# Two-layer trunk combining RWKV, latent attention, gated merge and MLP

A Trainium2 kernel in Tile, and a series of changes to it. Each change is traced through the code, then its result is given.

The kernel runs `NL` = 2 layers over 512 tokens, with features on 128 partitions. Each layer computes RWKV projections, a chunked RWKV recurrence, latent attention, a gated merge and an MLP. The projection matmuls use operands split into `hi` and `lo` parts and accumulate three products in PSUM tiles of the tags `g`, `a`, `b` and `c`; ScalarE and VectorE evacuate them, and GpSimd takes some SBUF-only arithmetic. TensorE follows the program order through `tc.manual_schedule`, and `fill` inserts steps of the generator `others` between the dependent parts. Tile orders the other engines by the reads and writes of tiles, and each tag has a fixed number of slots.

## The inputs

The reference program's inputs, by name, type and shape:

~~~text
x: float32 [1, 512, 1024]
positions: int32 [1, 512]
attn_norm: float32 [2, 1024]
w_in: float32 [2, 1024, 5536]
mla_q_a_norm: float32 [2, 384]
mla_wq_b: float32 [2, 384, 768]
mla_kv_a_norm: float32 [2, 256]
mla_wkv_b: float32 [2, 256, 1024]
mla_q_norm: float32 [2, 96]
mla_k_norm: float32 [2, 96]
mla_w_o: float32 [2, 512, 1024]
rwkv_mu: float32 [2, 1024]
rwkv_w0: float32 [2, 256]
rwkv_w2: float32 [2, 64, 256]
rwkv_a0: float32 [2, 256]
rwkv_a2: float32 [2, 64, 256]
rwkv_g2: float32 [2, 128, 256]
rwkv_k_k: float32 [2, 256]
rwkv_k_a: float32 [2, 256]
rwkv_r_k: float32 [2, 4, 64]
rwkv_ln_w: float32 [2, 256]
rwkv_ln_b: float32 [2, 256]
rwkv_w_o: float32 [2, 256, 1024]
rwkv_v1: float32 [1, 1024, 32]
rwkv_v_mu: float32 [1, 32]
rwkv_v0: float32 [1, 256]
rwkv_v2: float32 [1, 32, 256]
conv_w: float32 [2, 3, 256]
conv_w_o: float32 [2, 256, 1024]
w_out: float32 [2, 1024, 1024]
mlp_norm: float32 [2, 1024]
w_up: float32 [2, 1024, 4096]
w_down: float32 [2, 4096, 1024]
~~~

## The kernel

This version passes the check below. Parts that the changes do not touch are left out, as marked.

~~~python
import math
import numpy as np
import concourse.bass as bass
from concourse import mybir
F32 = mybir.dt.float32
F32R = mybir.dt.float32r
BF16 = mybir.dt.bfloat16
I32 = mybir.dt.int32
AF = mybir.ActivationFunctionType
ALU = mybir.AluOpType
AX = mybir.AxisListType
PSUM = bass.MemoryType.PSUM
P = 128
T = 512
D = 1024
NL = 2
NB = T // P
KD = D // P
DFF = 4096
RW = 256
C = 64
EPS = 1e-6
GN_EPS = 64e-5
HD = 96
SM_SCALE = HD ** -0.5
DECAY_C = math.exp(-0.5)
FC = {"ss": 9, "pk": 16, "am": 42, "tri0": 6, "tri1": 10, "join0": 22, "join1": 9, "join2": 8, "in1": 9, "py": 2,
      "pS": 6, "pc": 9, "pg": 6, "end": 8, "k0": 8, "kT": 6, "q0": 38, "q1": 38, "qT": 10,
      "att": [8, 6, 4, 2]}
WARM = 9
RW_ORDER = [6, 2, 0, 4, 3, 1, 5, 7]
WW = 512
def _cols(w):
    k, n = w.shape
    return w.reshape(k // P, P, n).transpose(1, 0, 2).reshape(P, -1)
def _blocks(inp, l):
    w_in = inp["w_in"][l]
    g0, a0, r0, c0 = 0, 3072, 3744, 4768
# ... lines 39 to 78 left out
PC = {}
# ... lines 80 to 85 left out
NPC = _n
def _params(inp, l):
    a = np.zeros((P, NPC), np.float32)
    def put(name, v):
        v = v.reshape(-1, P).T
        a[:, PC[name]:PC[name] + v.shape[1]] = v
# ... lines 92 to 105 left out
def _small(inp, l):
    a = np.zeros((P, 3 * RW), np.float32)
    a[0:64, 0:RW] = inp["rwkv_w2"][l]
    a[64:128, 0:RW] = inp["rwkv_a2"][l]
    a[:, RW:2 * RW] = inp["rwkv_g2"][l]
    if l > 0:
        a[32:64, 2 * RW:3 * RW] = inp["rwkv_v2"][l - 1]
    return a
# ... lines 114 to 131 left out
def trunk(tc, w, wkv, wq, xin, pos, pp, sm, rg, out, sizes):
    nc = tc.nc
    mm = nc.tensor.matmul
    from contextlib import ExitStack, nullcontext
    es = ExitStack()
    const = es.enter_context(tc.tile_pool(name="const", bufs=1))
    sb = es.enter_context(tc.tile_pool(name="sb", bufs=1))
    tiny = es.enter_context(tc.tile_pool(name="tiny", bufs=4))
    ps = es.enter_context(tc.tile_pool(name="ps", bufs=1, space=PSUM))
    dram = es.enter_context(tc.tile_pool(name="dram", bufs=1, space=bass.MemoryType.DRAM))
    BUFS = {"xg": 16, "mix": 8, "prep": 10, "am": 1, "ar": 4, "inv": 9, "tok": 2, "raw": 3, "hl": 4, "z": 2,
            "mg": 11, "col": 7, "g": 2, "a": 2, "b": 2, "c": 2}
    cnt = [0]
    def tl(tag, shape=(P, T), dt=F32, bufs=None):
        cnt[0] += 1
        if tag in ("prep", "mg") and tuple(shape) == (P, T):
            return sb.tile([P, 520 if tag == "prep" else T + 2], dt, tag=tag, name=f"{tag}_{cnt[0]}", bufs=BUFS[tag])[:, 0:T]
        return sb.tile(list(shape), dt, tag=tag, name=f"{tag}_{cnt[0]}", bufs=bufs or BUFS[tag])
    def pt(tag, shape=(P, T)):
        cnt[0] += 1
        return ps.tile(list(shape), F32, tag="ps_" + tag, name=f"p{tag}_{cnt[0]}", bufs=BUFS[tag])
    def tn(n, dt=F32, tag="t16"):
        cnt[0] += 1
        return tiny.tile([P, n], dt, tag=tag, name=f"{tag}_{cnt[0]}", bufs=14)
    V, A, G = nc.vector, nc.scalar, nc.gpsimd
    ident = const.tile([P, P], F32, name="ident")
    G.memset(ident, 1.0)
    G.affine_select(out=ident, in_=ident, compare_op=ALU.is_equal, fill=0.0, base=0,
                    pattern=[[-1, P]], channel_multiplier=1)
    ones = const.tile([P, 2], F32, name="ones")
    V.memset(ones, 1.0)
    mhalf = const.tile([P, 1], F32, name="mhalf")
    V.memset(mhalf, -0.5)
    warm = const.tile([P, 2], F32, name="warm")
    A.activation(out=warm, in_=ones, func=AF.Exp)
    ppt = [const.tile([P, NPC], F32, name=f"pp{l}") for l in range(NL)]
    nc.sync.dma_start(out=ppt[0], in_=pp[0])
    pwarm = pt("c", (P, P))
    for _ in range(WARM):
        mm(pwarm, ident, ident, start=True, stop=True)
    V.tensor_copy(warm, pwarm[:, 0:2])
    wpos = [0, 0]
    ahead = []
    def chain(mms):
        for i, (dst, a, b) in enumerate(mms):
            ins = mm(dst, a, b, start=(i == 0), stop=(i == len(mms) - 1))
            if i:
                tc.keep_in_program_order(ins)
    def weights():
        return ahead.pop(0) if ahead else load_weights()
    def load_weights(pieces=1):
        i, off = wpos
# ... lines 184 to 194 left out
    def load_kq(src):
        n = src.shape[1]
        raw = tl("raw", (P, WW))[:, 0:n]
        nc.sync.dma_start(out=raw, in_=src)
        hi = tl("prep", (P, 520), F32R)[:, 0:n]
        lo = tl("kql", (P, WW), F32R, bufs=4)[:, 0:n]
        A.copy(hi, raw)
        V.tensor_tensor(out=lo, in0=raw, in1=hi, op=ALU.subtract)
        return hi, lo
    def gemm_steps(dst, wb, acts, off=0, step=P):
        n = len(acts)
        for k, (ah, al) in enumerate(acts):
            if wb is None:
                if k % 4 == 0:
                    hi, lo = weights()
                c0 = (k % 4) * P
            else:
                hi, lo = wb
                c0 = off + k * step
            mm(dst, hi[:, c0:c0 + P], ah, start=(k == 0), stop=False)
            yield
            mm(dst, hi[:, c0:c0 + P], al, start=False, stop=False)
            yield
            mm(dst, lo[:, c0:c0 + P], ah, start=False, stop=(k == n - 1))
            yield
    def run(steps, between=None):
        for i, _ in enumerate(steps):
            if between is not None and i % 2:
                next(between, None)
    def gemm(*args):
        run(gemm_steps(*args))
    last_split = []
    def split(tag, src, scale=None, tag_lo=None):
        hi = tl(tag, (P, T), F32R)
        lo = tl(tag_lo or tag, (P, T), F32R)
        if scale is None:
            A.copy(hi, src)
            V.tensor_tensor(out=lo, in0=src, in1=hi, op=ALU.subtract)
        else:
            last_split[:] = [
                A.activation(out=hi, in_=src, func=AF.Copy, scale=scale),
                V.scalar_tensor_tensor(out=lo, in0=src, scalar=scale, in1=hi, op0=ALU.mult, op1=ALU.subtract)]
        return hi, lo
    def rsqrt(v, n):
        y = tn(n)
        G.tensor_tensor(out=y, in0=v, in1=mhalf.to_broadcast([P, n]), op=ALU.pow)
        return y
    def token_ssq_steps(p4, acc):
        for b in range(NB):
            mm(p4[:, b:b + 1], acc[:, b * P:(b + 1) * P], ones[:, 0:1], start=(b == 0), stop=(b == NB - 1))
        yield
    def mean_rsqrt(p4, n, width):
        v = tn(width)
        V.tensor_scalar(out=v, in0=p4, scalar1=1.0 / n, scalar2=EPS, op0=ALU.mult, op1=ALU.add)
        return rsqrt(v, width)
    def spread(rs, dst, pst):
        pb = pt(pst)
        for b in range(NB):
            e = tl("tok", (P, 4, C)).rearrange("p a b -> p (a b)")[:, 0:P]
            V.tensor_copy(e, rs[:, b:b + 1].to_broadcast([P, P]))
            nc.tensor.transpose(pb[:, b * P:(b + 1) * P], e, ident)
        A.copy(dst, pb)
    def norm_in(xt, gcol):
        return [split("xg", xt[:, k], gcol[:, k:k + 1]) for k in range(KD)]
# ... lines 259 to 272 left out
        def steps():
            p4 = pt("c", (P, NB))
            for _ in token_ssq_steps(p4, acc):
                yield
            rs = mean_rsqrt(p4, D, NB)
            if squared:
                r2 = tn(NB)
                V.tensor_tensor(out=r2, in0=rs, in1=rs, op=ALU.mult)
                rs = r2
            spread_at.append(lambda: spread(rs, dst, "c"))
        return dst, steps(), lambda: spread_at[0]()
    xd = dram.tile([P, KD * T], F32, name="x_spill")
    zd = [dram.tile([P, KD * T], F32, name=f"z_spill{l}") for l in range(NL)]
    vd = dram.tile([P, 2 * T], F32, name="v_spill")
# ... lines 287 to 294 left out
    identb = const.tile([P, P], BF16, name="identb")
    V.tensor_copy(identb, ident)
    headsel = const.tile([P, 2], F32, name="headsel")
# ... lines 298 to 300 left out
    bones = const.tile([P, P], F32, name="bones")
# ... lines 302 to 304 left out
    tmpa = sb.tile([P, T], F32, tag="inv", name="tmpa", bufs=BUFS["inv"])
    tmpb = sb.tile([P, T], F32, tag="inv", name="tmpb", bufs=BUFS["inv"])
    amask = const.tile([P, 2, 2, C], BF16, name="amask")
# ... lines 308 to 313 left out
    x0 = const.tile([P, 16, 32], BF16, name="x0")
    id32 = tmpa[:, 0:32]
    V.tensor_reduce(out=id32, in_=ident.rearrange("p (q c) -> p c q", q=4), axis=AX.X, op=ALU.add)
    V.tensor_copy(tmpb.rearrange("p (j u) -> p j u", u=16), id32.unsqueeze(2).to_broadcast([P, 32, 16]))
    V.transpose(tmpa, tmpb)
    V.tensor_copy(x0.rearrange("p a b -> p (a b)"), tmpa)
    smask = const.tile([P, T], BF16, name="smask")
    V.memset(smask, 1.0)
    V.memset(smask.rearrange("p (c t) -> p c t", t=C)[:, :, 0:1], 0.0)
    cmask = const.tile([P, P], BF16, name="cmask")
    V.memset(cmask, 0.0)
    G.affine_select(out=cmask, in_=cmask, compare_op=ALU.is_ge, fill=-1e30, base=0,
                    pattern=[[-1, P]], channel_multiplier=1)
    pos_i = const.tile([P, NB], I32, name="pos_i")
    nc.sync.dma_start(out=pos_i, in_=pos)
    pos_f = const.tile([P, NB], F32, name="pos_f")
    V.tensor_copy(pos_f, pos_i)
    freq = const.tile([P, 16], F32, name="freq")
    fr = np.float32(10000.0) ** (-(np.arange(16, dtype=np.float32) * np.float32(2.0) / np.float32(32)))
    for i in range(16):
        G.memset(freq[:, i:i + 1], float(fr[i]))
    NR = NB * 16
    ang = tl("z")[:, 0:NB * 16].rearrange("p (a b) -> p a b", b=16)
    V.tensor_tensor(out=ang, in0=pos_f.unsqueeze(2).to_broadcast([P, NB, 16]),
                    in1=freq.unsqueeze(1).to_broadcast([P, NB, 16]), op=ALU.mult)
    af = ang.rearrange("p a b -> p (a b)")
    def rounded(dst, src):
        ti = tl("prep", (P, 520), I32)[:, 0:NR]
        V.tensor_copy(ti, src)
        V.tensor_copy(dst, ti)
    two_pi = 2.0 * math.pi
    parts, rest = [], two_pi
    for _ in range(4):
        e = math.floor(math.log2(rest)) - 11
        c_ = math.floor(rest / 2.0 ** e) * 2.0 ** e
        parts.append(c_)
        rest -= c_
    nh, nl, ta, r_ = (tl("prep")[:, 0:NR] for i in range(4))
    V.tensor_scalar(out=ta, in0=af, scalar1=1.0 / (two_pi * 4096), scalar2=None, op0=ALU.mult)
    rounded(nh, ta)
# ... lines 354 to 368 left out
    cos = const.tile([P, NB, 16], F32, name="cos")
    sin = const.tile([P, NB, 16], F32, name="sin")
    halfpi = const.tile([P, 1], F32, name="halfpi")
    V.memset(halfpi, math.pi / 2)
    V.tensor_scalar(out=ta, in0=r_, scalar1=-1.0, scalar2=None, op0=ALU.mult)
    V.tensor_tensor(out=ta, in0=ta, in1=r_, op=ALU.max)
    A.activation(out=sin.rearrange("p a b -> p (a b)"), in_=r_, func=AF.Sin)
    A.activation(out=cos.rearrange("p a b -> p (a b)"), in_=ta, func=AF.Sin, scale=-1.0, bias=halfpi)
    rgt = []
    drv = []
    for l in range(NL):
        a = ppt[l]
        if l:
            nc.sync.dma_start(out=a, in_=pp[l])
        c_ = const.tile([P, 64], F32, name=f"rg{l}")
        nc.sync.dma_start(out=c_, in_=rg[l, 0].partition_broadcast(P))
        rgt.append(c_)
        d_ = const.tile([P, 13], F32, name=f"drv{l}")
        for k_, n_ in enumerate(("w0", "a0", "v0", "k_a")):
            V.tensor_scalar(out=d_[:, 2 * k_:2 * k_ + 2], in0=a[:, PC[n_]:PC[n_] + 2], scalar1=0.5,
                            scalar2=None, op0=ALU.mult)
        V.tensor_scalar(out=d_[:, 8:10], in0=d_[:, 6:8], scalar1=-1.0, scalar2=1.0,
                        op0=ALU.mult, op1=ALU.add)
        V.tensor_scalar(out=d_[:, 11:13], in0=a[:, PC["k_k"]:PC["k_k"] + 2], scalar1=-1.0, scalar2=None, op0=ALU.mult)
        V.memset(d_[:, 10:11], 1.0)
        V.scalar_tensor_tensor(out=d_[0:64, 10:11], in0=a[0:64, PC["qn"]:PC["qn"] + 1], scalar=SM_SCALE,
                               in1=a[0:64, PC["kn"]:PC["kn"] + 1], op0=ALU.mult, op1=ALU.mult)
        V.tensor_scalar(out=c_[:, 0:32], in0=c_[:, 0:32], scalar1=SM_SCALE, scalar2=None, op0=ALU.mult)
        drv.append(d_)
    es.enter_context(tc.manual_schedule(engines={mybir.EngineType.PE}))
    for l in range(NL):
        pr, dv, rgl = ppt[l], drv[l], rgt[l]
        sl = tl("sm", (P, 3 * RW), bufs=1)
        nc.sync.dma_start(out=sl, in_=sm[l])
        def pcol(name, k=0, n=1):
            return pr[:, PC[name] + k:PC[name] + k + n]
        xg = norm_in(xt, pr[:, PC["attn"]:PC["attn"] + 8]) if l else xg0
        rstd, normed_steps, normed_spread = norm_scale(xt, False, None if l else last_split[0])
        mixed = {}
        def shifted(c, mu, dst):
            p0, p1 = dst.start_partition(), dst.start_partition() + dst.shape[0]
            G.tensor_tensor(out=dst, in0=c[p0:p1, 0:T], in1=c[p0:p1, 1:T + 1], op=ALU.subtract)
            V.scalar_tensor_tensor(out=dst, in0=dst, scalar=mu, in1=c[p0:p1, 1:T + 1],
                                   op0=ALU.mult, op1=ALU.add)
        def rwkv_gemm(pst="g", between=None):
            pg = pt(pst)
            run(gemm_steps(pg, None, xg), between)
            return pg
        def rwkv_cols(t, pg):
            c = tl("col", (P, T + 1))
            V.memset(c[:, 0:1], 0.0)
            with tc.high_priority():
                V.tensor_tensor(out=c[:, 1:T + 1], in0=pg, in1=rstd, op=ALU.mult)
            m_ = tl("mix")
            shifted(c, pcol("mu", t), m_)
            mixed[t] = m_
        pgs = []
        at = 2 if l else 3
        for i, pst in enumerate(("g", "g", "a", "b", "a")):
            pgs.append(rwkv_gemm(pst, normed_steps if i == at else None))
            if i == at:
                normed_spread()
        for t in RW_ORDER[:3]:
            rwkv_cols(t, pgs.pop(0))
        ext = tl("ext", (P, T + 1), bufs=1)
        V.memset(ext[0:64, 0:1], 0.0)
        V.tensor_tensor(out=ext[0:64, 1:T + 1], in0=pgs[0][0:64], in1=rstd[0:64], op=ALU.mult)
        rwkv_cols(RW_ORDER[3], pgs[1])
        for t in RW_ORDER[4:]:
            rwkv_cols(t, rwkv_gemm())
        craw, mg, oc = [], [], []
        ob = []
        def evacuated(pg, c):
            with tc.high_priority():
                V.tensor_tensor(out=c, in0=pg, in1=rstd, op=ALU.mult)
            return c
        def gate_steps(z):
            pz = pt("g")
            yield from gemm_steps(pz, None, xg)
            with tc.high_priority():
                V.tensor_tensor(out=z, in0=pz, in1=rstd, op=ALU.mult)
                A.activation(out=z, in_=z, func=AF.Tanh, scale=0.5)
        def branch_steps(z, wb, acts, off, step, dst):
            po = pt("g")
            yield from gemm_steps(po, wb, acts, off, step)
            with tc.high_priority():
                V.scalar_tensor_tensor(out=dst, in0=z, scalar=1.0, in1=po, op0=ALU.add, op1=ALU.mult)
        def independent():
# ... lines 457 to 498 left out
        others = independent()
        def fill(n):
            for _ in range(n):
                next(others, None)
        TW = tl("prep")
# ... lines 504 to 512 left out
        eC = const.tile([P, 2, 8], F32, name=f"eC{l}")
        def bct(t_):
            return t_.rearrange("p (b c t) -> p b c t", b=NB, t=C)
        pss = pt("c", (P, NB, 2, 2))
# ... lines 517 to 547 left out
        AM = tl("am", (P, 4, NB, 2, P))
        for j in range(2):
            lw, a_ = lws[j], as_[j]
            V.tensor_scalar(out=lw, in0=lw, scalar1=-DECAY_C / 2, scalar2=-DECAY_C / 2, op0=ALU.mult, op1=ALU.add)
            W_ = tl("prep")
            V.tensor_tensor_scan(out=W_, data0=smask, data1=lw, initial=0.0, op0=ALU.mult, op1=ALU.add)
            k2 = tl("prep")
            V.tensor_scalar(out=k2, in0=a_, scalar1=dv[:, 6 + j:7 + j], scalar2=dv[:, 8 + j:9 + j],
                            op0=ALU.mult, op1=ALU.add)
            V.tensor_tensor(out=k2, in0=k2, in1=kt[j], op=ALU.mult)
            V.tensor_scalar(out=a_, in0=a_, scalar1=-0.5, scalar2=-0.5, op0=ALU.mult, op1=ALU.add)
            eW = tl("prep", (P, 8, C + 1))
            V.memset(eW[:, :, 0:1], 1.0)
            A.activation(out=eW[:, :, 1:C + 1], in_=W_.rearrange("p (c t) -> p c t", t=C), func=AF.Exp)
            eN = W_
            A.activation(out=eN, in_=W_, func=AF.Exp, scale=-1.0)
            V.tensor_copy(eC[:, j, :], eW[:, :, C])
            ex = tl("prep").rearrange("p (b h c) -> p b h c", b=NB, h=2)
            V.tensor_copy(ex, rs16v[:, :, j, :].unsqueeze(3).to_broadcast([P, NB, 2, C]))
            fill(FC["pk"])
            pk = pt("c")
            for b in range(NB):
                nc.tensor.transpose(pk[:, b * P:(b + 1) * P], ex[:, b].rearrange("p h c -> p (h c)"), ident)
            kk = tl("prep")
            V.scalar_tensor_tensor(out=kk, in0=kt[j], scalar=dv[:, 11 + j:12 + j], in1=pk, op0=ALU.mult, op1=ALU.mult)
            ar = tl("ar", (P, NB, 4, C))
            bk = tl("ar", (P, NB, 4, C))
            V.tensor_tensor(out=ar[:, :, 1:3], in0=bct(kk), in1=eW[:, :, 0:C].rearrange("p (b c) t -> p b c t", b=NB),
                            op=ALU.mult)
            V.tensor_tensor(out=ar[:, :, 0:4:3], in0=bct(rt[j]),
                            in1=eW[:, :, 1:C + 1].rearrange("p (b c) t -> p b c t", b=NB), op=ALU.mult)
            V.tensor_tensor(out=kk, in0=kk, in1=a_, op=ALU.mult)
            V.tensor_tensor(out=bk[:, :, 1:3], in0=bct(kk), in1=bct(eN), op=ALU.mult)
            V.tensor_tensor(out=bk[:, :, 0:4:3], in0=bct(k2), in1=bct(eN), op=ALU.mult)
            AR.append(ar)
            BK.append(bk)
            fill(FC["am"])
            for bb in range(2):
                pqs = [pt("ab"[hp], (P, 2, 2, P)) for hp in range(2)]
                for b2 in range(2):
                    for p in range(2):
                        b = 2 * bb + b2
                        for hp in range(2):
                            hs = slice(hp * C, hp * C + C)
                            mm(pqs[hp][:, b2, p], bk[hs, b, 2 * p:2 * p + 2].rearrange("k s t -> k (s t)"),
                               ar[hs, b, 2 * p:2 * p + 2].rearrange("k s t -> k (s t)"), start=True, stop=True)
                for hp in range(2):
                    V.tensor_tensor(out=AM[:, 2 * j + hp, 2 * bb:2 * bb + 2], in0=pqs[hp],
                                    in1=amask.rearrange("p a b c -> p a (b c)").unsqueeze(1).to_broadcast([P, 2, 2, P]),
                                    op=ALU.mult)
            if l > 0:
                s_ = vg[j]
                vf = tl("prep")
                nc.sync.dma_start(out=vf, in_=vd[:, j * T:(j + 1) * T])
                V.tensor_scalar(out=s_, in0=s_, scalar1=0.5, scalar2=0.5, op0=ALU.mult, op1=ALU.add)
                V.tensor_tensor(out=vf, in0=vf, in1=vt[j], op=ALU.subtract)
                V.tensor_tensor(out=vf, in0=vf, in1=s_, op=ALU.mult)
                V.tensor_tensor(out=vt[j], in0=vt[j], in1=vf, op=ALU.add)
            else:
                nc.sync.dma_start(out=vd[:, j * T:(j + 1) * T], in_=vt[j])
            V.scalar_tensor_tensor(out=k2, in0=rt[j], scalar=pcol("r_k", j), in1=k2, op0=ALU.mult, op1=ALU.mult)
            pb = pt("c")
# ... lines 610 to 716 left out
        def chunk_outputs(c, uv, R_, yb):
            p, b = c % 2, c // 2
            yr = halves[p]
            py = pt("c", (P, RW))
            for h, hs in enumerate(hss):
                mm(py[yr, hs], AM[:, h, b, p, yr], uv[:, hs], start=True, stop=True)
            yf = yb.rearrange("p h c -> p (h c)")
            if c:
                V.tensor_tensor(out=yf[yr], in0=py[yr], in1=R_[yr], op=ALU.add)
            else:
                A.copy(yf[yr], py[yr])
        def group_norm(yb):
            mn = tn(4)
            V.tensor_reduce(out=mn, in_=yb, axis=AX.X, op=ALU.add)
            V.tensor_scalar(out=mn, in0=mn, scalar1=-1.0 / C, scalar2=None, op0=ALU.mult)
            V.tensor_tensor(out=yb, in0=yb, in1=mn.unsqueeze(2).to_broadcast([P, 4, C]), op=ALU.add)
            sq = tl("tok", (P, 4, C))
            A.activation(out=sq, in_=yb, func=AF.Square)
            vr = tn(4)
            V.tensor_reduce(out=vr, in_=sq, axis=AX.X, op=ALU.add)
            V.tensor_scalar(out=vr, in0=vr, scalar1=1.0 / C, scalar2=GN_EPS, op0=ALU.mult, op1=ALU.add)
            rs = rsqrt(vr, 4)
            V.tensor_tensor(out=yb, in0=yb, in1=rs.unsqueeze(2).to_broadcast([P, 4, C]), op=ALU.mult)
        def feature_major(b, yb):
            pq = pt("c", (P, 2, P))
            for j in range(2):
                nc.tensor.transpose(pq[:, j], yb[:, 2 * j:2 * j + 2].rearrange("p h c -> p (h c)"), ident)
            for j in range(2):
                V.tensor_scalar(out=yt[j][:, b * P:(b + 1) * P], in0=pq[:, j],
                                scalar1=pcol("ln_w", j), scalar2=pcol("ln_b", j), op0=ALU.mult, op1=ALU.add)
        codes = []
        def code_split(t):
            gcol = pcol("kva", t) if t < 2 else pcol("qa", t - 2)
            hi = tl("prep", (P, 520), F32R)[:, 0:T]
            A.activation(out=hi, in_=craw[t], func=AF.Copy, scale=gcol)
            lo = tl("col", (P, T + 1), F32R)[:, 0:T]
            V.scalar_tensor_tensor(out=lo, in0=craw[t], scalar=gcol, in1=hi, op0=ALU.mult, op1=ALU.subtract)
            codes.append((hi, lo))
# ... lines 755 to 760 left out
        for c in range(8):
# ... lines 762 to 764 left out
            if c:
# ... lines 766 to 768 left out
                R_ = tl("rr", (P, RW), bufs=2)
# ... lines 770 to 773 left out
                if p == 0:
                    group_norm(last[3])
                    normed_y.append((b - 1, last[3]))
            else:
                R_ = rv
            if p == 1 and b < 3:
                inputs = chunk_inputs(b + 1)
                next(inputs)
            pu = pt("a", (P, RW))
            for h, hs in enumerate(hss):
                mm(pu[rr, hs], Zf[h // 2][rr, (h % 2) * 4 + b], R_[rr, hs], start=True, stop=True)
            V.tensor_copy(uv[rr], pu[rr])
            if 1 <= c <= 5:
                code_split(c - 1)
            if p == 0:
                yb = tl("yb", (P, 4, C), bufs=2)
            last = c, uv, R_, yb
            if c == 7:
                break
            fill(FC["pS"])
            pS = pt("a", (P, 2, P))
            for j, js in enumerate(jss):
                mm(pS[:, j], bkt[:, js], uv[:, js], start=True, stop=True)
            eb = tl("ebd", (P, 2, P), bufs=1)
            G.tensor_tensor(out=eb, in0=bones.unsqueeze(1).to_broadcast([P, 2, P]),
                            in1=eC[:, :, c:c + 1].to_broadcast([P, 2, P]), op=ALU.mult)
            Sn = tl("st", (P, 2, P), bufs=2)
            if c:
                V.tensor_tensor(out=Sn, in0=pS, in1=S, op=ALU.add)
                V.tensor_tensor(out=Sn, in0=Sn, in1=eb, op=ALU.mult)
            else:
                V.tensor_tensor(out=Sn, in0=pS, in1=eb, op=ALU.mult)
            S = Sn
            if normed_y and p == 1:
                feature_major(*normed_y.pop(0))
            if p == 1 and b < 3:
                next(inputs)
            else:
                fill(FC["pc"])
        def rope(dst, src, c3, s3, n):
            t1 = tl("ta", (P, 4, 16), bufs=2)
            t2 = tl("ta", (P, 4, 16), bufs=2)
            x1, x2 = src[:, :, 0:16], src[:, :, 16:32]
            V.tensor_tensor(out=t1[:, 0:n], in0=x1, in1=c3, op=ALU.mult)
            G.tensor_tensor(out=t2[:, 0:n], in0=x2, in1=s3, op=ALU.mult)
            V.tensor_tensor(out=dst[:, :, 0:16], in0=t1[:, 0:n], in1=t2[:, 0:n], op=ALU.subtract)
            t1 = tl("ta", (P, 4, 16), bufs=2)
            t2 = tl("ta", (P, 4, 16), bufs=2)
            V.tensor_tensor(out=t1[:, 0:n], in0=x1, in1=s3, op=ALU.mult)
            G.tensor_tensor(out=t2[:, 0:n], in0=x2, in1=c3, op=ALU.mult)
            V.tensor_tensor(out=dst[:, :, 16:32], in0=t1[:, 0:n], in1=t2[:, 0:n], op=ALU.add)
        def shared_key():
# ... lines 826 to 829 left out
            V.tensor_copy(kpe, pq)
            kpr = tl("tok2", (P, NB, 32), bufs=1)
            sqp = tl("tok", (P, 4, C))[:, :, 0:32]
            A.activation(out=sqp, in_=kpe, func=AF.Square)
            sspe = tn(NB, tag="t16")
            V.tensor_reduce(out=sspe, in_=sqp, axis=AX.X, op=ALU.add)
            V.tensor_tensor(out=kpe, in0=kpe, in1=rgl[:, 32:64].unsqueeze(1).to_broadcast([P, NB, 32]), op=ALU.mult)
            rope(kpr, kpe, cos, sin, NB)
            return kpr, sspe
        kq1 = tl("am", (P, 8, T))
        kT, qT, Vm = [], [], []
        def heads_ssq(src, w, ss):
            for h in range(4):
                jk = tl("tok", (P, 4, C))
                A.activation(out=jk.rearrange("p h c -> p (h c)")[:, 0:w], in_=src[:, h, 0:w], func=AF.Square,
                             accum_out=ss[:, h:h + 1])
        def k_products(hf):
            wk = [load_kq(wkv[l, hf, kc]) for kc in range(2)]
            Vm.append([tl("mix").rearrange("p (b h c) -> p b h c", b=2, h=4) for _ in range(2)])
            ss, kfs = tn(16), []
            for b in range(NB):
                blk = slice(b * P, (b + 1) * P)
                pk = pt("a")
                for kc in range(2):
                    ch, cl = ckv[kc]
                    whi, wlo = wk[kc]
                    mm(pk, ch[:, blk], whi, start=(kc == 0), stop=False)
                    mm(pk, ch[:, blk], wlo, start=False, stop=False)
                    mm(pk, cl[:, blk], whi, start=False, stop=(kc == 1))
                pk4 = pk.rearrange("p (h c) -> p h c", c=P)
                A.activation(out=Vm[hf][b // 2][:, b % 2], in_=pk4[:, :, C:2 * C], func=AF.Copy, scale=rs_kv[:, b:b + 1])
                kf = tl("inv")[:, 0:4 * HD].rearrange("p (h c) -> p h c", c=HD)
                V.tensor_scalar(out=kf[:, :, 0:C], in0=pk4[:, :, 0:C], scalar1=rs_kv[:, b:b + 1], scalar2=None, op0=ALU.mult)
                heads_ssq(kf, C, ss[:, 4 * b:4 * b + 4])
                kfs.append(kf)
            s4 = ss.rearrange("p (b h) -> p b h", b=NB)
            V.tensor_tensor(out=s4, in0=s4, in1=sspe.unsqueeze(2).to_broadcast([P, NB, 4]), op=ALU.add)
            return kfs, mean_rsqrt(ss, HD, 16)
        def k_finish(hf, kfs, rk):
            kT.append([tl("ar", (P, 2, T)) for _ in range(2)] if hf == 0 else [kq1[:, 0:2], kq1[:, 2:4]])
            for b in range(NB):
                blk = slice(b * P, (b + 1) * P)
                kf, rb = kfs[b], rk[:, 4 * b:4 * b + 4].unsqueeze(2)
                V.tensor_tensor(out=kf[:, :, 0:C], in0=kf[:, :, 0:C], in1=rb.to_broadcast([P, 4, C]), op=ALU.mult)
                G.tensor_tensor(out=kf[:, :, C:HD], in0=kpr[:, b].unsqueeze(1).to_broadcast([P, 4, 32]),
                                in1=rb.to_broadcast([P, 4, 32]), op=ALU.mult)
                fill(FC["kT"])
                pq = pt("b", (P, 4, P))
                for h in range(4):
                    nc.tensor.transpose(pq[0:HD, h], kf[:, h], ident)
                for i in range(2):
                    A.copy(kT[hf][i][0:HD, :, blk], pq[0:HD, 2 * i:2 * i + 2])
        def q_products(hf):
            wqs = [load_kq(wq[l, hf, kc]) for kc in range(3)]
            ss, qfs = tn(16), []
            for b in range(NB):
                blk = slice(b * P, (b + 1) * P)
                pk = pt("a", (P, 384))
                for kc in range(3):
                    ch, cl = cq[kc]
                    whi, wlo = wqs[kc]
                    mm(pk, ch[:, blk], whi, start=(kc == 0), stop=False)
                    mm(pk, ch[:, blk], wlo, start=False, stop=False)
                    mm(pk, cl[:, blk], whi, start=False, stop=(kc == 2))
                qf = tl("inv")[:, 0:4 * HD].rearrange("p (h c) -> p h c", c=HD)
                V.tensor_scalar(out=qf.rearrange("p h c -> p (h c)"), in0=pk, scalar1=rs_q[:, b:b + 1], scalar2=None, op0=ALU.mult)
                heads_ssq(qf, HD, ss[:, 4 * b:4 * b + 4])
                qfs.append(qf)
            return qfs, mean_rsqrt(ss, HD, 16)
        def q_finish(hf, qfs, rk):
            qT.append([tl("ar", (P, 2, T)) for _ in range(2)] if hf == 0 else [kq1[:, 4:6], kq1[:, 6:8]])
            for b in range(NB):
                blk = slice(b * P, (b + 1) * P)
                qf = qfs[b]
                G.tensor_tensor(out=qf, in0=qf, in1=rk[:, 4 * b:4 * b + 4].unsqueeze(2).to_broadcast([P, 4, HD]), op=ALU.mult)
                qr = tl("tok", (P, 4, C))[:, :, 0:32]
                V.tensor_tensor(out=qr, in0=qf[:, :, C:HD], in1=rgl[:, 0:32].unsqueeze(1).to_broadcast([P, 4, 32]), op=ALU.mult)
                rope(qf[:, :, C:HD], qr, cos[:, b].unsqueeze(1).to_broadcast([P, 4, 16]),
                     sin[:, b].unsqueeze(1).to_broadcast([P, 4, 16]), 4)
                fill(FC["qT"])
                pq = pt("b", (P, 4, P))
                for h in range(4):
                    nc.tensor.transpose(pq[0:HD, h], qf[:, h], ident)
                for i in range(2):
                    A.activation(out=qT[hf][i][0:HD, :, blk], in_=pq[0:HD, 2 * i:2 * i + 2], func=AF.Copy,
                                 scale=dv[0:HD, 10:11])
        ckv, cq = codes[:2], codes[2:]
        kpr, sspe = shared_key()
        kf0 = k_products(0)
        chunk_outputs(*last)
        group_norm(last[3])
        normed_y.append((3, last[3]))
        feature_major(*normed_y.pop(0))
        sg = mixed[7]
        A.activation(out=sg, in_=sg, func=AF.Tanh, scale=0.5)
        V.tensor_scalar(out=sg, in0=sg, scalar1=0.5, scalar2=0.5, op0=ALU.mult, op1=ALU.add)
        kf1 = k_products(1)
        feature_major(*normed_y.pop(0))
        fill(FC["k0"])
        k_finish(0, *kf0)
        qf0 = q_products(0)
        for j in range(2):
            pg = pt("a")
            mm(pg, sl[:, RW + j * P:RW + (j + 1) * P], sg, start=True, stop=True)
            V.tensor_tensor(out=yt[j], in0=yt[j], in1=bon[j], op=ALU.add)
            V.tensor_tensor(out=yt[j], in0=yt[j], in1=pg, op=ALU.mult)
            hi = tl("mix", (P, T), F32R)
            A.copy(hi, yt[j])
            lo = tl("col", (P, T + 1), F32R)[:, 0:T] if j else tl("mix", (P, T), F32R)
            V.tensor_tensor(out=lo, in0=yt[j], in1=hi, op=ALU.subtract)
            ob.append((hi, lo))
        k_finish(1, *kf1)
        qf1 = q_products(1)
        fill(FC["q0"])
        q_finish(0, *qf0)
        fill(FC["q1"])
        q_finish(1, *qf1)
        oa = [(tl("prep", (P, T), F32R), tl("prep", (P, T), F32R)) for _ in range(4)]
        nms, rsums, pos_ = {}, {}, {}
        def scores(hf, b, h):
# ... lines 950 to 953 left out
            psc = pt("a")
            mm(psc[:, 0:n], qT[hf][h // 2][0:HD, h % 2, b * P:n], kT[hf][h // 2][0:HD, h % 2, 0:n], start=True, stop=False)
            mm(psc[:, n - P:n], identb, cmask, start=False, stop=True)
            V.tensor_reduce(out=nm[:, h:h + 1], in_=psc[:, 0:n], axis=AX.X, op=ALU.max, negate=True)
            pe = tl("inv")
# ... lines 959 to 963 left out
        def transposed(pe, b, h):
            n = (b + 1) * P
            pq = pt("b")
            for kb in range(b + 1):
                nc.tensor.transpose(pq[:, kb * P:(kb + 1) * P], pe[:, kb * P:(kb + 1) * P], ident)
            pT = tl("inv")
            (V.tensor_copy if h % 2 else A.copy)(pT[:, 0:n], pq[:, 0:n])
            return pT
        def values(hf, b, pT):
            blk = slice(b * P, (b + 1) * P)
            po = pt("c", (P, 2, P))
            for f in range(2):
                for kb in range(b + 1):
                    for i in range(2):
                        mm(po[halves[i], f], Vm[hf][kb // 2][:, kb % 2, 2 * f + i], pT[2 * f + i][:, kb * P:(kb + 1) * P],
                           start=(kb == 0), stop=(kb == b))
            for f in range(2):
                hi, lo = oa[2 * hf + f]
                A.copy(hi[:, blk], po[:, f])
                V.tensor_tensor(out=lo[:, blk], in0=po[:, f], in1=hi[:, blk], op=ALU.subtract)
        units = [(hf, b, h) for hf in range(2) for b in range(NB) for h in range(4)]
        pes, pTs = {}, {}
        for i in range(len(units) + 3):
            if i < len(units):
                pes[i] = scores(*units[i])
                fill(FC["att"][units[i][1]])
            else:
                fill(FC["end"])
            if 2 <= i < len(units) + 2:
                pTs[i - 2] = transposed(pes.pop(i - 2), *units[i - 2][1:])
            if i >= 6 and i % 4 == 2:
                hf, b, _ = units[i - 3]
                values(hf, b, [pTs.pop(k) for k in range(i - 6, i - 2)])
        run(others)
        merged = []
        for m in range(8):
            wb = weights()
            z = tl("z")
            nc.sync.dma_start(out=z, in_=zd[l][:, m * T:(m + 1) * T])
            run(branch_steps(z, wb, oa, 0, P, z))
            G.tensor_tensor(out=mg[m], in0=mg[m], in1=z, op=ALU.add)
            if m % 2 == 0:
                mh = tl("ar", (P, 2, T), F32R)
            lo = tl("mix", (P, T), F32R)
            A.copy(mh[:, m % 2], mg[m])
            V.tensor_tensor(out=lo, in0=mg[m], in1=mh[:, m % 2], op=ALU.subtract)
            merged.append((mh[:, m % 2], lo))
        xt = tl("am", (P, KD, T))
        for i in range(2):
            nc.sync.dma_start(out=xt[:, 4 * i:4 * i + 4].rearrange("p a t -> p (a t)"),
                              in_=xsrc[:, i * 4 * T:(i + 1) * 4 * T])
        for m in range(8):
            pg = pt("g")
            gemm(pg, None, merged)
            xm = xt[:, m]
            V.scalar_tensor_tensor(out=xm, in0=pg, scalar=0.5, in1=xm, op0=ALU.mult, op1=ALU.add)
        h2 = norm_in(xt, pr[:, PC["mlp"]:PC["mlp"] + 8])
        rstd2, h2_steps, h2_spread = norm_scale(xt, True)
        ptags = ["g", "a", "b", "c"]
        pi = 0
        for q in range(4):
            us = []
            for m in range(8):
                pu = pt(ptags[pi % 4])
                pi += 1
                run(gemm_steps(pu, None, h2), h2_steps if (q, m) == (0, 1) else None)
                if (q, m) == (0, 2):
                    h2_spread()
# ... lines 1032 to 1056 left out
def kernel(**inputs):
# ... lines 1058 to 1063 left out
    for name, a in packed.items():
        arrays[f"in_{name}_dram"] = a
        args.append(nc.dram_tensor(f"in_{name}_dram", a.shape, mybir.dt.from_np(a.dtype), kind="ExternalInput").ap())
    args.append(nc.dram_tensor("out_0_dram", (P, KD * T), F32, kind="ExternalOutput").ap())
# ... lines 1068 to 1073 left out
~~~

## The check

Each version is built for the chip and then run in the instruction-level simulator with its race detector on. The run must end, and the outputs must be finite and agree with the reference within bounds. A version can fail by a data race (a PSUM bank conflict among them), a semaphore race, a deadlock, NaN or inf, wrong values, a read of memory that it has not written, or a refusal by the build. The simulator fills memory that was never written with NaN and refuses most reads of bytes that still belong to an earlier tile. Tile gives a tile its slot at its first write; tiles of one tag take their slots in the order in which the code first writes them, while other ready work may be reordered; a deadlock over slots is found when the kernel is built.

## Change 1, to the kernel above

~~~diff
--- before.py
+++ after.py
@@ -25,8 +25,8 @@
 SM_SCALE = HD ** -0.5
 DECAY_C = math.exp(-0.5)
 FC = {"ss": 9, "pk": 16, "am": 42, "tri0": 6, "tri1": 10, "join0": 22, "join1": 9, "join2": 8, "in1": 9, "py": 2,
-      "pS": 6, "pc": 9, "pg": 6, "end": 8, "k0": 8, "kT": 6, "q0": 38, "q1": 38, "qT": 10,
-      "att": [8, 6, 4, 2]}
+      "pS": 6, "pc": 9, "pr": 3, "pg": 6, "end": 8, "k0": 8, "kT": 6, "q0": 38, "q1": 38, "qT": 10,
+      "att": [8, 6, 4, 3]}
 WARM = 9
 RW_ORDER = [6, 2, 0, 4, 3, 1, 5, 7]
 WW = 512
@@ -152,7 +152,7 @@
         return ps.tile(list(shape), F32, tag="ps_" + tag, name=f"p{tag}_{cnt[0]}", bufs=BUFS[tag])
     def tn(n, dt=F32, tag="t16"):
         cnt[0] += 1
-        return tiny.tile([P, n], dt, tag=tag, name=f"{tag}_{cnt[0]}", bufs=14)
+        return tiny.tile([P, n], dt, tag=tag, name=f"{tag}_{cnt[0]}", bufs=18)
     V, A, G = nc.vector, nc.scalar, nc.gpsimd
     ident = const.tile([P, P], F32, name="ident")
     G.memset(ident, 1.0)
@@ -572,13 +572,14 @@
             V.scalar_tensor_tensor(out=kk, in0=kt[j], scalar=dv[:, 11 + j:12 + j], in1=pk, op0=ALU.mult, op1=ALU.mult)
             ar = tl("ar", (P, NB, 4, C))
             bk = tl("ar", (P, NB, 4, C))
-            V.tensor_tensor(out=ar[:, :, 1:3], in0=bct(kk), in1=eW[:, :, 0:C].rearrange("p (b c) t -> p b c t", b=NB),
-                            op=ALU.mult)
-            V.tensor_tensor(out=ar[:, :, 0:4:3], in0=bct(rt[j]),
-                            in1=eW[:, :, 1:C + 1].rearrange("p (b c) t -> p b c t", b=NB), op=ALU.mult)
-            V.tensor_tensor(out=kk, in0=kk, in1=a_, op=ALU.mult)
-            V.tensor_tensor(out=bk[:, :, 1:3], in0=bct(kk), in1=bct(eN), op=ALU.mult)
-            V.tensor_tensor(out=bk[:, :, 0:4:3], in0=bct(k2), in1=bct(eN), op=ALU.mult)
+            with tc.high_priority():
+                V.tensor_tensor(out=ar[:, :, 1:3], in0=bct(kk), in1=eW[:, :, 0:C].rearrange("p (b c) t -> p b c t", b=NB),
+                                op=ALU.mult)
+                V.tensor_tensor(out=ar[:, :, 0:4:3], in0=bct(rt[j]),
+                                in1=eW[:, :, 1:C + 1].rearrange("p (b c) t -> p b c t", b=NB), op=ALU.mult)
+                V.tensor_tensor(out=kk, in0=kk, in1=a_, op=ALU.mult)
+                V.tensor_tensor(out=bk[:, :, 1:3], in0=bct(kk), in1=bct(eN), op=ALU.mult)
+                V.tensor_tensor(out=bk[:, :, 0:4:3], in0=bct(k2), in1=bct(eN), op=ALU.mult)
             AR.append(ar)
             BK.append(bk)
             fill(FC["am"])
@@ -798,15 +799,17 @@
             G.tensor_tensor(out=eb, in0=bones.unsqueeze(1).to_broadcast([P, 2, P]),
                             in1=eC[:, :, c:c + 1].to_broadcast([P, 2, P]), op=ALU.mult)
             Sn = tl("st", (P, 2, P), bufs=2)
-            if c:
-                V.tensor_tensor(out=Sn, in0=pS, in1=S, op=ALU.add)
-                V.tensor_tensor(out=Sn, in0=Sn, in1=eb, op=ALU.mult)
-            else:
-                V.tensor_tensor(out=Sn, in0=pS, in1=eb, op=ALU.mult)
+            with tc.high_priority():
+                if c:
+                    V.tensor_tensor(out=Sn, in0=pS, in1=S, op=ALU.add)
+                    V.tensor_tensor(out=Sn, in0=Sn, in1=eb, op=ALU.mult)
+                else:
+                    V.tensor_tensor(out=Sn, in0=pS, in1=eb, op=ALU.mult)
             S = Sn
             if normed_y and p == 1:
                 feature_major(*normed_y.pop(0))
             if p == 1 and b < 3:
+                fill(FC["pr"])
                 next(inputs)
             else:
                 fill(FC["pc"])
@@ -849,7 +852,7 @@
             ss, kfs = tn(16), []
             for b in range(NB):
                 blk = slice(b * P, (b + 1) * P)
-                pk = pt("a")
+                pk = pt("ab"[b % 2])
                 for kc in range(2):
                     ch, cl = ckv[kc]
                     whi, wlo = wk[kc]
@@ -871,7 +874,7 @@
                 blk = slice(b * P, (b + 1) * P)
                 kf, rb = kfs[b], rk[:, 4 * b:4 * b + 4].unsqueeze(2)
                 V.tensor_tensor(out=kf[:, :, 0:C], in0=kf[:, :, 0:C], in1=rb.to_broadcast([P, 4, C]), op=ALU.mult)
-                G.tensor_tensor(out=kf[:, :, C:HD], in0=kpr[:, b].unsqueeze(1).to_broadcast([P, 4, 32]),
+                V.tensor_tensor(out=kf[:, :, C:HD], in0=kpr[:, b].unsqueeze(1).to_broadcast([P, 4, 32]),
                                 in1=rb.to_broadcast([P, 4, 32]), op=ALU.mult)
                 fill(FC["kT"])
                 pq = pt("b", (P, 4, P))
@@ -884,7 +887,7 @@
             ss, qfs = tn(16), []
             for b in range(NB):
                 blk = slice(b * P, (b + 1) * P)
-                pk = pt("a", (P, 384))
+                pk = pt("ab"[b % 2], (P, 384))
                 for kc in range(3):
                     ch, cl = cq[kc]
                     whi, wlo = wqs[kc]
@@ -920,14 +923,14 @@
         group_norm(last[3])
         normed_y.append((3, last[3]))
         feature_major(*normed_y.pop(0))
-        sg = mixed[7]
-        A.activation(out=sg, in_=sg, func=AF.Tanh, scale=0.5)
+        sg = tl("col", (P, T + 1))[:, 0:T]
+        A.activation(out=sg, in_=mixed[7], func=AF.Tanh, scale=0.5)
         V.tensor_scalar(out=sg, in0=sg, scalar1=0.5, scalar2=0.5, op0=ALU.mult, op1=ALU.add)
         kf1 = k_products(1)
-        feature_major(*normed_y.pop(0))
         fill(FC["k0"])
         k_finish(0, *kf0)
         qf0 = q_products(0)
+        feature_major(*normed_y.pop(0))
         for j in range(2):
             pg = pt("a")
             mm(pg, sl[:, RW + j * P:RW + (j + 1) * P], sg, start=True, stop=True)
@@ -1001,7 +1004,7 @@
             z = tl("z")
             nc.sync.dma_start(out=z, in_=zd[l][:, m * T:(m + 1) * T])
             run(branch_steps(z, wb, oa, 0, P, z))
-            G.tensor_tensor(out=mg[m], in0=mg[m], in1=z, op=ALU.add)
+            (V if m > 5 else G).tensor_tensor(out=mg[m], in0=mg[m], in1=z, op=ALU.add)
             if m % 2 == 0:
                 mh = tl("ar", (P, 2, T), F32R)
             lo = tl("mix", (P, T), F32R)
~~~

It adjusts fill counts, priorities, `t16` buffers and engine choices, alternates `pk` between PSUM tags, gives `sg` its own `col` tile, and moves the last `feature_major` after `q_products(0)`. Two things are to be checked: whether the seven `col` slots can hold `sg` alongside the `lo` tiles still needed, and whether every block of `yt` is written before `bon` is added.

`BUFS` gives `"col": 7`. `code_split` runs for `1 <= c <= 5` and leaves five `lo` tiles there. `sg` is the sixth, and the `lo` of the gate loop with `j` equal to 1 is the seventh. The `c` tiles of `rwkv_cols` end with `shifted`, ahead of all of these. Two of the five belong to `ckv`, whose last reader is `k_products(1)`, a call that stands before the seventh is written. Seven slots therefore suffice. The Tanh now reads `mixed[7]` once, ahead of `k_products(1)`, so that `mix` slot is not kept for the gate matmuls.

`normed_y` receives blocks 0, 1 and 2 at `c` = 2, 4 and 6, and block 3 after the loop. Inside the loop `feature_major` runs at `c` = 3 and 5, since `c == 7` breaks out first. The call before `sg` takes block 2, and the call after `q_products(0)` takes block 3. Four writes of 128 columns fill all 512 columns of each `yt[j]`. The add of `bon[j]` stands after them and waits for them as their reader.

The `pk` tiles now share tag `b` with the `pq` tiles of `k_finish` and `q_finish`. Each of these tiles is read out into SBUF by instructions that need no later TensorE work, so no slot waits for a matmul queued behind it.

Extra `fill` steps only advance `others` sooner, in the same sequence, so its weight blocks keep their order.

Verdict: it passes the check.

Result: the version passed the check.

## Change 2, on top of change 1

~~~diff
--- before.py
+++ after.py
@@ -152,7 +152,7 @@
         return ps.tile(list(shape), F32, tag="ps_" + tag, name=f"p{tag}_{cnt[0]}", bufs=BUFS[tag])
     def tn(n, dt=F32, tag="t16"):
         cnt[0] += 1
-        return tiny.tile([P, n], dt, tag=tag, name=f"{tag}_{cnt[0]}", bufs=18)
+        return tiny.tile([P, n], dt, tag=tag, name=f"{tag}_{cnt[0]}", bufs=14)
     V, A, G = nc.vector, nc.scalar, nc.gpsimd
     ident = const.tile([P, P], F32, name="ident")
     G.memset(ident, 1.0)
@@ -930,7 +930,6 @@
         fill(FC["k0"])
         k_finish(0, *kf0)
         qf0 = q_products(0)
-        feature_major(*normed_y.pop(0))
         for j in range(2):
             pg = pt("a")
             mm(pg, sl[:, RW + j * P:RW + (j + 1) * P], sg, start=True, stop=True)
@@ -1004,7 +1003,7 @@
             z = tl("z")
             nc.sync.dma_start(out=z, in_=zd[l][:, m * T:(m + 1) * T])
             run(branch_steps(z, wb, oa, 0, P, z))
-            (V if m > 5 else G).tensor_tensor(out=mg[m], in0=mg[m], in1=z, op=ALU.add)
+            G.tensor_tensor(out=mg[m], in0=mg[m], in1=z, op=ALU.add)
             if m % 2 == 0:
                 mh = tl("ar", (P, 2, T), F32R)
             lo = tl("mix", (P, T), F32R)
~~~

It returns the `t16` buffer count to 14, removes the `feature_major` call after `q_products(0)`, and issues every merge add into `mg` on GpSimd. Two things are to be checked: whether all four blocks of each `yt[j]` are written before `bon[j]` is added, and whether 14 `t16` slots cover the `tn` tiles that are live together.

`feature_major(b, yb)` writes only columns `b * P:(b + 1) * P` of `yt[0]` and `yt[1]`. `normed_y` receives four entries: blocks 0, 1 and 2 at `c` = 2, 4 and 6, and `normed_y.append((3, last[3]))` after the loop. The pops are fewer. The loop pops at `c` = 3 and 5, because `c == 7` leaves before the call, and one call stands before `sg`. Three pops take blocks 0, 1 and 2, and block 3 stays in the list.

The gate loop then executes `V.tensor_tensor(out=yt[j], in0=yt[j], in1=bon[j], op=ALU.add)` over all 512 columns. For `j` = 0 it reads columns 384 to 511 of `yt[0]`, which hold only what the slot held before this tile. The simulator refuses that read, and a chip would carry stale values into the gate product.

At `k_products(1)` the `tn` values are `rs_kv`, `rs_q`, `sspe`, the first `rk`, three of `group_norm` and three of the call itself. That is ten against 14 slots. The merge adds touch only SBUF tiles, which GpSimd can reach.

Verdict: it reads memory that it has not written, or goes out of bounds.

Result: the version read memory that it had not written, or went out of bounds.

~~~text
RuntimeError: Attempt to read data for sbuf tensor mix_379_1807 (id: 357) accessed memory that's potentially conflicting with
  - mix_91_522 (line 149, 
~~~

## Change 3, on top of change 1

~~~diff
--- before.py
+++ after.py
@@ -152,7 +152,7 @@
         return ps.tile(list(shape), F32, tag="ps_" + tag, name=f"p{tag}_{cnt[0]}", bufs=BUFS[tag])
     def tn(n, dt=F32, tag="t16"):
         cnt[0] += 1
-        return tiny.tile([P, n], dt, tag=tag, name=f"{tag}_{cnt[0]}", bufs=18)
+        return tiny.tile([P, n], dt, tag=tag, name=f"{tag}_{cnt[0]}", bufs=14)
     V, A, G = nc.vector, nc.scalar, nc.gpsimd
     ident = const.tile([P, P], F32, name="ident")
     G.memset(ident, 1.0)
@@ -887,7 +887,7 @@
             ss, qfs = tn(16), []
             for b in range(NB):
                 blk = slice(b * P, (b + 1) * P)
-                pk = pt("ab"[b % 2], (P, 384))
+                pk = pt("a", (P, 384))
                 for kc in range(3):
                     ch, cl = cq[kc]
                     whi, wlo = wqs[kc]
~~~

It returns the `t16` buffer count to 14 and places every `pk` of `q_products` under PSUM tag `a` instead of alternating between `a` and `b`. Two things are to be checked: whether each `ps_a` slot is read out before a later `pk` overwrites it, and whether 14 `t16` slots cover the `tn` tiles that are live together.

`BUFS` gives `"a": 2`. Each `pk` of `q_products` receives nine matmuls and has one reader, the `V.tensor_scalar` that writes `qf`. The third `pk` takes the first one's slot, and its matmuls wait for that read. The read needs one of nine `inv` slots. `k_finish(0)` precedes `q_products(0)` on TensorE and its transposes are the last readers of the first four `kf`, so four `kf` and four `qf` make eight. `k_finish(1)` likewise precedes `q_products(1)`, which leaves eight `qf`. No read therefore waits for work queued behind its `pk`. A tile of 384 floats is 1536 bytes, inside one 2 KiB bank, and the page "PSUM — Partial Sum Buffer" of the Trainium skill confines the clearing by a first matmul to that bank.

In the printed attention code the `tn` tiles are most numerous around `k_products(1)`: `rs_kv`, `rs_q`, `sspe`, the first `rk`, three of `group_norm`, and `ss`, `v` and `y` of the call itself. That is ten. In `q_products`, `rs_kv` and `sspe` are already finished and each call adds three, so 14 slots cover the need, as they did in the kernel above, which makes the same `tn` calls.

Verdict: it passes the check.

Result: the version passed the check.

## Change 4, to the kernel above

~~~diff
--- before.py
+++ after.py
@@ -338,7 +338,7 @@
                     in1=freq.unsqueeze(1).to_broadcast([P, NB, 16]), op=ALU.mult)
     af = ang.rearrange("p a b -> p (a b)")
     def rounded(dst, src):
-        ti = tl("prep", (P, 520), I32)[:, 0:NR]
+        ti = tl("prep", (P, T), I32)[:, 0:NR]
         V.tensor_copy(ti, src)
         V.tensor_copy(dst, ti)
     two_pi = 2.0 * math.pi
@@ -398,8 +398,6 @@
     es.enter_context(tc.manual_schedule(engines={mybir.EngineType.PE}))
     for l in range(NL):
         pr, dv, rgl = ppt[l], drv[l], rgt[l]
-        sl = tl("sm", (P, 3 * RW), bufs=1)
-        nc.sync.dma_start(out=sl, in_=sm[l])
         def pcol(name, k=0, n=1):
             return pr[:, PC[name] + k:PC[name] + k + n]
         xg = norm_in(xt, pr[:, PC["attn"]:PC["attn"] + 8]) if l else xg0
@@ -422,11 +420,21 @@
             m_ = tl("mix")
             shifted(c, pcol("mu", t), m_)
             mixed[t] = m_
-        pgs = []
-        at = 2 if l else 3
-        for i, pst in enumerate(("g", "g", "a", "b", "a")):
-            pgs.append(rwkv_gemm(pst, normed_steps if i == at else None))
-            if i == at:
+        pgs = [pt(pst) for pst in ("g", "g", "a", "b")]
+        for k, (ah, al) in enumerate(xg):
+            hi, lo = weights()
+            for t, pg in enumerate(pgs):
+                c = slice(t * P, (t + 1) * P)
+                mm(pg, hi[:, c], ah, start=(k == 0), stop=False)
+                mm(pg, hi[:, c], al, start=False, stop=False)
+                mm(pg, lo[:, c], ah, start=False, stop=(k == KD - 1))
+        for _ in normed_steps:
+            pass
+        sl = tl("sm", (P, 3 * RW), bufs=1)
+        nc.sync.dma_start(out=sl, in_=sm[l])
+        pgs.append(pt("a"))
+        for i, _ in enumerate(gemm_steps(pgs[4], None, xg)):
+            if i == 14:
                 normed_spread()
         for t in RW_ORDER[:3]:
             rwkv_cols(t, pgs.pop(0))
~~~

It accumulates the first four projections together, taking one `weights()` block per k-tile, runs `normed_steps` afterwards, calls `normed_spread` inside the fifth projection, loads `sl` later, and changes the shape requested for `ti`. Two things are to be checked: whether `normed_spread` fills `rstd` before `rwkv_cols` reads it, and whether each block's four column slices hold the four projections' weights for that k-tile.

`for _ in normed_steps:` runs the generator to its end, so `spread_at` holds its entry. `gemm_steps` yields 24 times for eight k-tiles, so `i == 14` is reached and `normed_spread()` writes `rstd`. Every `rwkv_cols` stands after that loop and waits for that write. The first place holds. `ti` still gets a 520-column tile, because `tl` widens `prep` requests of shape (P, T).

`gemm_steps` with `wb` as `None` shows the layout of the stream, which the diff does not repack: a block is fetched when `k % 4 == 0`, and `c0 = (k % 4) * P` picks the k-tile. Projection `t`, k-tile `k`, thus lies in block `2t + k // 4`, slice `k % 4`. The new loop reads block `k`, slice `t`. Eight blocks are consumed either way, so the later stream stays aligned and nothing stops.

Of the 32 pairs, only `t` = 0 with `k` = 0 and `t` = 3 with `k` = 7 agree. Projection 1 at `k` = 0, for instance, multiplies by projection 0's k-tile 1. The inputs of `mixed[6]`, `mixed[2]`, `mixed[0]` and `ext` are finite sums with the wrong weights, and the output inherits them.

Verdict: it gives wrong values.

Result: the version gave wrong values.

~~~text
output 0 (1, 512, 1024): relative error 9.666e-01 (under 2e-2 is asked for); farthest at (0, 381, 384): -14.655068397521973 for 12.267674446105957
~~~
